# A change to a kernel

A Trainium2 kernel in raw Bass. Each change is traced through the code before it is run; then its result is given, and at the end why.

## The inputs

From the reference program:

~~~python
D_MODEL = 1024
BATCH = 1
SEQ = 256
DEPTH = 2
N_MIXERS = 2
N_A = (DEPTH + 1) // 2
N_B = DEPTH // 2
LRU_WIDTH = D_MODEL
N_LRU_BLOCKS = 4
LRU_BLOCK = LRU_WIDTH // N_LRU_BLOCKS
CONV_WIDTH = 4
LRU_C = 8.0
A_MIN = 0.9
A_MAX = 0.999
HEAD_DIM = 64
N_HEADS = D_MODEL // HEAD_DIM
Q_BLOCK = 128
D_FF = int(math.ceil(8 * D_MODEL / 3 / 256)) * 256
RMS_EPS = 1e-6
DEPTH_2 = 1
MOBA_HEADS = 8
MOBA_HEAD_DIM = 64
MOBA_WIDTH = MOBA_HEADS * MOBA_HEAD_DIM
MOBA_BLOCK = 256
MOBA_TOPK = 3
MOBA_QCHUNK = 128
HGRN_HEADS = 4
HGRN_KDIM = 128
HGRN_VDIM = 128
HGRN_WIDTH = HGRN_HEADS * HGRN_VDIM
HGRN_CHUNK = 64
LOG_DECAY_MASK = -1e4
EXP_CLIP = 30.0
REL_BUCKETS = 32
REL_MAX_DIST = 2048
PLE_DIM = 256
NEG_INF = -1e30
IN_COLS = (MOBA_WIDTH,) * 4 + (HGRN_HEADS * HGRN_KDIM,) * 2 + (HGRN_WIDTH,) * 2 + (D_MODEL,) * 2
IN_WIDTH = sum(IN_COLS)
_drawn_inputs = setup_inputs
def setup_inputs(seed=0):
    out = dict(first_inputs(seed))
    for name, value in second_inputs(seed + 1).items():
        if name != "x":
            out[name + "_2"] = value
    return out
def setup_inputs(seed=0):
    import zlib
    import numpy as np
    out = dict(_drawn_inputs(seed))
    spreads = {}
    factors = {'lru_gate_b': 8.0,
     'q_norm_gain_2': 8.0,
     'k_norm_gain_2': 8.0,
     'hgrn_out_gain_2': 4.085,
     'rel_bias_2': 5.824}
    for name, (base, spread) in spreads.items():
        noise = np.random.default_rng([zlib.crc32(name.encode()), seed]).standard_normal(out[name].shape)
        drawn = base * np.exp(spread * noise) if base else spread * noise
        out[name] = jnp.asarray(drawn.astype(out[name].dtype))
    for name, factor in factors.items():
        out[name] = (out[name] * factor).astype(out[name].dtype)
    return out
~~~

## The kernel

This version passes the check below. Parts that the changes do not touch are left out, as marked.

~~~python
from contextlib import ExitStack
import concourse.bass as bass
from concourse import mybir
F32 = mybir.dt.float32
F32R = mybir.dt.float32r
U32 = mybir.dt.uint32
ALU = mybir.AluOpType
ACT = mybir.ActivationFunctionType
P = 128
S = 256
D = 1024
DT = D // P
FF = 2816
PAIR = 2 * S
# ... lines 15 to 18 left out
AHEAD = 3
EPS = 1e-6
MASKED = -1e30
LRU_C = 8.0
# ... lines 23 to 29 left out
STAGES = {}
_c = _b = 0
for _name, _n, _banks in (
    ("rec_a", 3, 1), ("gates_a", 1, 4), ("rec_b", 1, 1), ("branch_a", 1, 1), ("gates_b", 1, 4),
    ("branch_b", 3, 1), ("lru_out", 4, 1),
    ("ffn_in0", 22, 1), ("ffn_out0", 11, 0), ("qkv", 12, 1), ("attn_out", 4, 1),
    ("ffn_in1", 22, 1), ("ffn_out1", 11, 0), ("mix_in", 24, 1), ("up_a", 2, 2), ("up_b", 2, 2),
    ("out2", 4, 1), ("ple", 1, 4), ("ple_gate", 4, 1),
):
    STAGES[_name] = (_c, _n, _b)
# ... lines 40 to 42 left out
ROWS_A = (("mix_norm", 16), ("ffn_norm", 16), ("final_norm", 8), ("b_in", 16), ("conv_w", 32),
# ... lines 44 to 46 left out
COL = {}
_r = 0
for _name, _n in ROWS_A + ROWS_B:
    COL[_name] = _r
    _r += _n
N_A = sum(n for _, n in ROWS_A)
# ... lines 53 to 59 stand in the diff
    _r += _n
N_CONST = _r
MIX_ORDER = (0, 1, 2, 3, 4, 5, 10, 11, 8, 9, 12, 13, 6, 7, 14, 15, 16, 17, 18, 19, 20, 21, 22, 23)
def at(i, step, base):
    return base if i is None else i * step + base
def build(nc, t, out):
    ctx = ExitStack()
    with ctx:
        def sb(name, shape, dt=F32):
            return ctx.enter_context(nc.sbuf_tensor(name, shape, dt))
        def sem(name):
            return ctx.enter_context(nc.semaphore(name))
# ... lines 72 to 74 left out
        const = sb("const", [P, N_CONST])
# ... lines 76 to 83 left out
        par = sb("par", [P, N_A + N_B])
        small = sb("small", [P, 104])
# ... lines 86 to 89 left out
        x_tok = over("x_tok", 0, [P, 2, D])
        prow = over("prow", 17, [P, 2, P])
        bucket_bias = over("bucket_bias", 65, [8, 384])
        recp = over("recp", 8, [P, DT, S + 3])
        rc = over("rc", 17, [P, 4, PAIR])
# ... lines 95 to 101 left out
        yhi = over("yhi", 65, [P, DT, S], F32R)
        ylo = over("ylo", 0, [P, DT, S], F32R)
        p_tok = over("p_tok", 74, [P, 2, S])
# ... lines 105 to 142 left out
        bias = over("bias", 54, [P, 8, S])
# ... lines 144 to 154 left out
        bank = [ctx.enter_context(nc.psum_tensor(f"bank{n}", [P, PAIR], F32)) for n in range(8)]
        bias_dram = nc.dram_tensor("bias_scratch", (8, 384), F32, kind="Internal").ap()
        def cst(name, n=128):
            return const[:, CONST[name]:CONST[name] + n]
        ident = cst("ident")
        c8, nc8, lbv, omlb = small[:, 0:8], small[:, 8:16], small[:, 16:20], small[:, 20:24]
        sp_a, sp_b = small[:, 24:32], small[:, 32:40]
        lb_a, lb_b = small[:, 40:44], small[:, 44:48]
        eps = small[:, 48:49]
        q_gain = small[:, 49:50]
# ... lines 165 to 187 stand in the diff
        z_mm, z_read, l_ready, nl_ready, s_mm, arg_ready, w_ready, pv_mm, o_hi, o_lo = map(
            sem, ("z_mm", "z_read", "l_ready", "nl_ready", "s_mm", "arg_ready", "w_ready",
                  "pv_mm", "o_hi", "o_lo"))
        bias_mm, bias_read, msq, mss, msd, mn_ready = map(
            sem, ("bias_mm", "bias_read", "msq", "mss", "msd", "mn_ready"))
        sc_mm, sc_read, nm_ready, p_exp, p_ready, pt_mm, pt_read, mpv_mm, mpv_read = map(
            sem, ("sc_mm", "sc_read", "nm_ready", "p_exp", "p_ready", "pt_mm", "pt_read",
                  "mpv_mm", "mpv_read"))
        gate_sig, ya_ready, ya_hi, ya_lo = map(sem, ("gate_sig", "ya_ready", "ya_hi", "ya_lo"))
        f_in, f_ready, k_sig, lv_sub, lv_exp, lv_ready, lv_mm, lv_read = map(
            sem, ("f_in", "f_ready", "k_sig", "lv_sub", "lv_exp", "lv_ready", "lv_mm", "lv_read"))
# ... lines 199 to 203 left out
        dve_own, act_own = sem("dve_own"), sem("act_own")
        w_in = t["lru_w_in"][0].rearrange("(k p) (c n) -> c p k n", p=P, n=S)
# ... lines 206 to 220 left out
        def _(sp):
            def load(i, c, src):
                slot = c % RAWS
                if i is not None or c >= RAWS:
                    sp.wait_ge(lo_dve, at(i, 4, c - RAWS + 1))
                    sp.wait_ge(lo_pool, at(i, 4, c - RAWS + 1))
                n = src.shape[-1]
                if len(src.shape) == 4:
                    for g in range(2):
                        sp.dma_start(raw[:, slot, g * HALF:(g + 1) * HALF].rearrange("p (k n) -> p k n", n=n),
                                     src[:, g]).then_inc(raw_full[slot], 16)
# ... lines 232 to 240 stand in the diff
                for c in range(2):
                    load(None, c0 + c, w_ffn_in[layer, c % 2, 0])
                with sp.Fori(0, 5) as i:
# ... lines 244 to 247 left out
                with sp.Fori(0, 2) as i:
                    for j in range(4):
# ... lines 250 to 257 stand in the diff
                (0, "final_norm", t["final_norm"].rearrange("(t p) -> t p", p=P)),
                (0, "b_in", t["lru_b_in"][0].rearrange("(t p) -> t p", p=P)),
                (0, "conv_w", t["lru_conv_w"][0].rearrange("j (t p) -> (j t) p", p=P)),
                (0, "conv_b", t["lru_conv_b"][0].rearrange("(t p) -> t p", p=P)),
                (0, "gate_b", t["lru_gate_b"][0].rearrange("g (t p) -> (g t) p", p=P)),
                (1, "lam", t["lru_lambda"][0].rearrange("(t p) -> t p", p=P)),
                (1, "b_out", t["lru_b_out"][0].rearrange("(t p) -> t p", p=P)),
                (1, "norm_gain", t["norm_gain_2"][0].rearrange("(t p) -> t p", p=P)),
# ... lines 266 to 272 stand in the diff
                r0 = COL[name] - N_A
# ... lines 274 to 280 stand in the diff
            stage("gates_b", lambda c: w_gate[1])
            stage("branch_b", lambda c: w_in[1 + c])
            stage("lru_out", lambda c: w_lru_out[c])
            ffn(0)
            stage("qkv", lambda c: w_qkv[c % 3, c // 3])
# ... lines 286 to 300 left out
        def _(pool):
# ... lines 302 to 310 left out
            def branch_cube(c):
                pool.wait_ge(br_cube, c + 1)
                nc.gpsimd.tensor_tensor(gsq[:, c % 2, :], gsq[:, c % 2, :], gel[:, c, :], ALU.mult)\
                    .then_inc(br_in, 1)
            def gated_input(n):
                pool.wait_ge(ig_ready, n + 1)
                nc.gpsimd.tensor_tensor(ig[:, n, :], ig[:, n, :], rc[:, n, :], ALU.mult)\
                    .then_inc(ix_ready, 1)
            for c in range(12):
                lo(None, c)
                if c == 8:
                    gated_input(0)
                    gated_input(1)
                    branch_square(0)
                if c == 9:
# ... lines 326 to 334 stand in the diff
            for c in range(CHUNKS // 4 * 4, CHUNKS):
                lo(None, c)
        @block.tensor
        def _(pe):
# ... lines 339 to 369 left out
            def columns(i, c, b, hi, lo, k_tiles=DT, cols=S, tok=False):
                chunk_ready(i, c)
                for q in range(cols // S):
                    pe.wait_ge(banks_read, at(i, 4, b + q + 1))
                    dst = bank[(b + q) % 4]
                    for m in range(2):
                        for k in range(k_tiles):
                            ends = dict(start=k == 0, stop=k == k_tiles - 1)
                            d = dst[:, m * S:(m + 1) * S]
                            if tok:
                                last = product_tok(d, c % RING, k * cols, hi[:, k, m * P:(m + 1) * P],
                                                   lo[:, k, m * P:(m + 1) * P], **ends)
                            else:
                                last = product(d, c % RING, k * cols + q * S + m * P, hi[:, k, :],
                                               lo[:, k, :], **ends)
                last.then_inc(chunk_done, 1)
            def statistics(n):
                pe.wait_ge(ss_done, n + 1)
                nc.tensor.matmul(bank[7][:, 0:S], cst("mean_d"), ssum[:, 0:S], start=True, stop=False)
                nc.tensor.matmul(bank[7][:, 0:S], cst("mean_d"), ssum[:, S:], start=False, stop=True)\
                    .then_inc(mean_ready, 1)
            def token_factors(n, k):
                pe.wait_ge(rs_ready, n + 1)
                for m in range(2):
                    last = nc.tensor.matmul(bank[7][:, m:m + 1], rs[0:1, m * P:(m + 1) * P],
# ... lines 395 to 414 stand in the diff
                                 const[0:33, CONST["bucket"]:CONST["bucket"] + 384],
                                 start=True, stop=True).then_inc(bkt_t, 1)
                pe.wait_ge(s_p, 16)
# ... lines 418 to 421 left out
                last.then_inc(p_t, 1)
            def gates(name, n0):
                c, _, b0 = STAGES[name]
                chunk_ready(None, c)
                for q in range(4):
                    n = n0 + q % 2
                    if q < 2:
                        pe.wait_ge(rc_lo, n + 1)
                    pe.wait_ge(banks_read, b0 + q + 1)
# ... lines 431 to 434 left out
                                           rclo[:, 2 * n + k, :], k == 0, k == 1)
                    last.then_inc(gate_mm if q < 3 else chunk_done, 1)
# ... lines 437 to 442 stand in the diff
            gates("gates_a", 0)
            for name in ("rec_b", "branch_a"):
                columns(None, STAGES[name][0], STAGES[name][2], xhi, xlo)
            gates("gates_b", 2)
            c0, _, b0 = STAGES["branch_b"]
            for c in range(3):
# ... lines 449 to 458 stand in the diff
                columns_first(c0, b0, xhi, xlo, x_lo, 4 * n)
                statistics(n)
                columns(None, c0 + 1, b0 + 1, xhi, xlo)
# ... lines 462 to 465 left out
                def rows(i, c, hi, lo, first, final):
# ... lines 467 to 507 left out
                    nc.tensor.matmul(bank[4 + n][:, 0:S], cst("suffix"), nl[:, n, 0:S],
                                     start=True, stop=False)
                    nc.tensor.matmul(bank[4 + n][:, P:S], cst("neg"), nl[:, n, S:384],
                                     start=False, stop=True)
                    nc.tensor.matmul(bank[4 + n][:, S:384], cst("suffix"), nl[:, n, S:384],
                                     start=True, stop=True).then_inc(s_mm, 1)
# ... lines 514 to 539 left out
            c0a, _, b0a = STAGES["attn_out"]
# ... lines 541 to 555 left out
                nc.tensor.matmul(bank[4 + n][:, :], cst("anti"),
                                 bias_rev[:, 2 * n:2 * n + 2, :].rearrange("p a n -> p (a n)"),
                                 start=True, stop=True).then_inc(bias_mm, 1)
# ... lines 559 to 561 left out
            def head_squares(kind):
                pe.wait_ge(msq, kind + 1)
                src = (e_even, qe)[kind]
# ... lines 565 to 689 left out
        def _(act):
            own = [0]
            def link(ins):
                own[0] += 1
                ins.then_inc(act_own, 1)
                act.wait_ge(act_own, own[0])
            def split(i, c):
                gate_chunks = sum(g <= c and g % RAWS == c % RAWS for g in
                                  (STAGES["gates_a"][0], STAGES["gates_b"][0]))
                act.wait_ge(raw_full[c % RAWS], at(i, 32, 16 * (c // RAWS + 1 + gate_chunks)))
                act.wait_ge(chunk_done, at(i, 4, c + 1))
                nc.scalar.activation(whi[:, c % RING, :], raw[:, c % RAWS, :], ACT.Copy)\
                    .then_inc(hi_done, 1)
            def ahead(c):
                if c + AHEAD < CHUNKS:
                    split(None, c + AHEAD)
# ... lines 706 to 719 left out
            def norm_pair(n, xn, j):
                act.wait_ge(xg_ready, 4 * xn + j + 1)
                nc.scalar.activation(pair(xhi, j), xg[:, j % 2, :], ACT.Copy).then_inc(x_hi, 1)
                norm_square(n, j)
            def norm_root(n):
# ... lines 725 to 745 stand in the diff
            def gate_sigmoids(name, n0):
                c, _, b0 = STAGES[name]
                act.wait_ge(banks_read, b0 - 1 + 5)
                for q in range(4):
                    if q < 3:
                        act.wait_ge(gate_mm, 3 * (n0 // 2) + q + 1)
                    else:
                        act.wait_ge(chunk_done, c + 5)
                    n = n0 + q % 2
                    for m in range(2):
                        cols = slice(m * S, (m + 1) * S)
                        f = COL["gate_b"] + DT * (q // 2) + 2 * n + m
                        ins = nc.scalar.activation((rg, ig)[q // 2][:, n, cols],
                                                   bank[(b0 + q) % 4][:, cols], ACT.Sigmoid,
                                                   bias=par[:, f:f + 1])
                    ins.then_inc(banks_read, 1)
# ... lines 762 to 767 stand in the diff
                                         scale=nc8[:, f:f + 1]).then_inc(a_ready, 1)
                for f in range(2 * n0, 2 * n0 + 4):
                    cols = slice(f % 2 * S, (f % 2 + 1) * S)
                    if f == 2 * n0:
                        act.wait_ge(a_ready, 4 * n0 + 4)
                    nc.scalar.activation(rg[:, f // 2, cols], rg[:, f // 2, cols], ACT.Tanh,
                                         scale=c8[:, f:f + 1]).then_inc(a_ready, 1)
            def gate_root(n0):
                for n in (n0, n0 + 1):
                    act.wait_ge(m2_ready, n + 1)
                    nc.scalar.activation(rg[:, n, :], rg[:, n, :], ACT.Sqrt).then_inc(mult_ready, 1)
            def branch_square(c):
                act.wait_ge(br_z, c + 1)
                nc.scalar.activation(gsq[:, c % 2, :], gel[:, c, :], ACT.Square).then_inc(br_sq, 1)
            def branch_tanh(c):
                act.wait_ge(br_in, c + 1)
                nc.scalar.activation(gsq[:, c % 2, :], gsq[:, c % 2, :], ACT.Tanh, scale=GELU_IN)\
                    .then_inc(br_tanh, 1)
# ... lines 786 to 797 stand in the diff
            ahead(STAGES["gates_a"][0])
            rec_hi(2)
            act.wait_ge(bkt_done, 1)
# ... lines 801 to 806 stand in the diff
            gate_root(0)
            ahead(STAGES["gates_b"][0])
# ... lines 809 to 835 stand in the diff
                c0, _, b0 = STAGES[f"ffn_in{layer}"]
                def gated(i, c, q, par_q):
                    split(i, c0 + c + AHEAD)
                    act.wait_ge(banks_read, at(i, 4, b0 + c + 5))
# ... lines 840 to 891 left out
            act.wait_ge(bkt_out, 16)
            src = bass.AP(bias_dram.tensor, 0, [[1, P], [384, 8], [1, S]])
# ... lines 894 to 902 stand in the diff
                norm_square(4, j)
            norm_root(4)
# ... lines 905 to 908 left out
            def sigmoid_to_tmp(c, src):
                act.wait_ge(banks_read, b0 + c + 5)
                nc.scalar.activation(xg[:, c % 2, :], src, ACT.Sigmoid).then_inc(gate_sig, 1)
            def head_square(kind):
                act.wait_ge(banks_read, b0 + 2 * kind + 2 + 4)
                src, dst = ((mq, e_even), (mk, qe))[kind]
# ... lines 915 to 923 left out
            def moba_exp(g):
                act.wait_ge(nm_ready, g + 1)
                for n in range(4):
                    for m, (s0, s1) in enumerate(((0, S), (S, 384))):
                        col = 2 * n + m
                        ins = nc.scalar.activation(pp_[:, n, s0:s1], pp_[:, n, s0:s1], ACT.Exp,
                                                   bias=nmx[:, col:col + 1],
# ... lines 931 to 942 left out
            def decay_ln():
                for n in range(HGRN_HEADS):
                    nc.scalar.activation(lf_b[:, n * S:(n + 1) * S], lf_b[:, n * S:(n + 1) * S], ACT.Ln,
                                         scale=lbv[:, n:n + 1], bias=1.0)
# ... lines 947 to 1029 left out
        def _(dve):
            own = [0]
            def mark(ins):
                own[0] += 1
                ins.then_inc(dve_own, 1)
                return own[0]
            def link(ins):
                dve.wait_ge(dve_own, mark(ins))
            def split(i, c):
                dve.wait_ge(hi_done, at(i, 4, c + 1))
                nc.vector.tensor_tensor(wlo[:, c % RING, :HALF], raw[:, c % RAWS, :HALF],
                                        whi[:, c % RING, :HALF].bitcast(F32), ALU.subtract)\
                    .then_inc(lo_dve, 1)
            def ahead(c):
                if c + AHEAD < CHUNKS:
                    split(None, c + AHEAD)
# ... lines 1046 to 1049 left out
            def col(name, n=0):
                return par[:, COL[name] + n:COL[name] + n + 1]
            def norm_gain(n, xn, j, gain):
# ... lines 1053 to 1061 left out
            def norm_lo(xn, j):
                dve.wait_ge(x_hi, 4 * xn + j + 1)
                nc.vector.tensor_tensor(pair(xlo, j), xg[:, j % 2, :], pair(xhi, j).bitcast(F32),
                                        ALU.subtract).then_inc(x_lo, 1)
            def norm_sum(n, j):
                dve.wait_ge(sq_ready, 4 * n + j + 1)
                if j:
                    if j > 1:
                        dve.wait_ge(ss_acc, 3 * n + j - 1)
                    nc.vector.tensor_tensor(ssum[:, :], ssum[:, :], sq[:, j % 2, :], ALU.add)\
                        .then_inc(ss_acc, 1)
                    if j == 3:
                        dve.wait_ge(ss_acc, 3 * n + 3)
                        dve.sem_inc(ss_done, 1)
            def norm_factor(n):
                dve.wait_ge(sd_ready, n + 1)
                link(nc.vector.reciprocal(rs[:, 0:S], sq[:, 0, 0:S]))
                nc.vector.tensor_copy(rs[:, S:], rs[:, 0:S]).then_inc(rs_ready, 1)
                dve.wait_ge(rs_ready, n + 1)
            def token_factors(k):
# ... lines 1082 to 1096 stand in the diff
                    .then_inc(banks_read, 1)
# ... lines 1098 to 1127 stand in the diff
                                    -1.0, None, ALU.mult)
            taps = [par[:, COL["conv_w"] + n * DT:COL["conv_w"] + (n + 1) * DT] for n in range(4)]
            link(nc.vector.tensor_tensor(conv_bias, taps[0], taps[1], ALU.add))
            link(nc.vector.tensor_tensor(conv_bias, conv_bias, taps[2], ALU.add))
            link(nc.vector.tensor_tensor(conv_bias, conv_bias, taps[3], ALU.add))
# ... lines 1133 to 1135 left out
            def recurrent(name, c, j):
                c0, _, b0 = STAGES[name]
                dve.wait_ge(banks_read, b0 + c - 1 + 5)
                dve.wait_ge(chunk_done, c0 + c + 5)
                nc.vector.tensor_tensor(recp[:, 2 * j:2 * j + 2, 3:],
                                        bank[(b0 + c) % 4][:, :].rearrange("p (a n) -> p a n", a=2),
                                        rs[:, :].rearrange("p (a n) -> p a n", a=2), ALU.mult)\
# ... lines 1143 to 1167 stand in the diff
                dve.wait_ge(rc_hi, j + 1)
                nc.vector.tensor_tensor(pair(rclo, j), rc[:, j, :], pair(rchi, j).bitcast(F32),
                                        ALU.subtract).then_inc(rc_lo, 1)
            def branch(name, c, j):
                c0, _, b0 = STAGES[name]
                dve.wait_ge(banks_read, b0 + c - 1 + 5)
                evacuate(None, c0 + c, b0 + c, gel[:, j, :])
                read(b0 + c)
                for m in range(2):
                    z = gel[:, j, m * S:(m + 1) * S]
                    ins = nc.vector.tensor_scalar(z, z, col("b_in", 2 * j + m), None, ALU.add)
                ins.then_inc(br_z, 1)
            def branch_poly(j):
                dve.wait_ge(br_sq, j + 1)
                nc.vector.tensor_scalar(gsq[:, j % 2, :], gsq[:, j % 2, :], GELU_CUBE, 1.0,
                                        ALU.mult, ALU.add).then_inc(br_cube, 1)
            def branch_cube(j):
                dve.wait_ge(br_cube, j + 1)
                nc.vector.tensor_tensor(gsq[:, j % 2, :], gsq[:, j % 2, :], gel[:, j, :], ALU.mult)\
                    .then_inc(br_in, 1)
            def branch_gelu(j):
                dve.wait_ge(br_tanh, j + 1)
                link(nc.vector.scalar_tensor_tensor(out=gel[:, j, :], in0=gsq[:, j % 2, :], scalar=1.0,
                                                    in1=gel[:, j, :], op0=ALU.add, op1=ALU.mult))
# ... lines 1192 to 1198 left out
            def scan(n):
# ... lines 1200 to 1202 left out
                for m in range(2):
                    cols = slice(m * S, (m + 1) * S)
# ... lines 1205 to 1207 left out
            def output(n):
                nc.vector.scalar_tensor_tensor(out=rc[:, n, :], in0=gel[:, n, :], scalar=0.5,
                                               in1=ig[:, n, :], op0=ALU.mult, op1=ALU.mult)\
                    .then_inc(y_ready, 1)
            def output_lo(n):
                dve.wait_ge(y_ready, n + 1)
                dve.wait_ge(y_hi, n + 1)
                nc.vector.tensor_tensor(pair(ylo, n), rc[:, n, :], pair(yhi, n).bitcast(F32),
                                        ALU.subtract).then_inc(y_lo, 1)
            c0 = STAGES["rec_a"][0]
            for c in range(3):
                ahead(c0 + c)
                if c:
                    conv_lo(c - 1)
# ... lines 1222 to 1227 stand in the diff
            conv_lo(2)
            dve.wait_ge(p_hi, 1)
            nc.vector.tensor_tensor(whole(plo), bank[6][:, :], whole(phi).bitcast(F32),
                                    ALU.subtract).then_inc(p_lo, 1)
# ... lines 1232 to 1238 left out
            branch("branch_a", 0, 0)
            ahead(STAGES["gates_b"][0])
            branch_poly(0)
            scan(0)
# ... lines 1243 to 1279 stand in the diff
                    ins = nc.vector.scalar_tensor_tensor(
                        out=h[:, j, cols], in0=bank[(b0l + j) % 4][:, cols],
# ... lines 1282 to 1288 stand in the diff
                c0, _, b0 = STAGES[f"ffn_in{layer}"]
                def gated(i, c, q, par_q):
                    split(i, c0 + c + AHEAD)
# ... lines 1292 to 1294 left out
                    dve.wait_ge(banks_read, at(i, 4, b0 + c + 5))
# ... lines 1296 to 1298 left out
                    dve.wait_ge(banks_read, at(i, 4, b0 + c + 6))
# ... lines 1300 to 1320 left out
                dve.wait_ge(chunk_done, c0 + 10 + 5)
            def ffn_residual(layer):
                def update(j):
                    nc.vector.tensor_tensor(h[:, j, :], bank[4 + j][:, :], h[:, j, :], ALU.add)\
                        .then_inc(acc_read, 1)
# ... lines 1326 to 1332 stand in the diff
                for n in heads:
                    dve.wait_ge(z_mm, 4 * g + HEAD_ORDER.index(n) + 1)
                    nc.vector.tensor_tensor(zz[:, n, :], bank[4 + n][:, 0:384], cst("causal", 384), ALU.add)\
# ... lines 1336 to 1360 left out
            for g in range(GROUPS):
                for q in range(3):
# ... lines 1363 to 1377 left out
                    if q == 2:
                        if g == 0:
                            token_factors(0)
                        dve.wait_ge(chunk_done, c + 5)
# ... lines 1382 to 1384 left out
                        ins.then_inc(banks_read, 1)
            c0a, _, b0a = STAGES["attn_out"]
            logits_out(GROUPS - 1)
            ahead(c0a)
            neg_log_fail(GROUPS - 1)
# ... lines 1390 to 1402 stand in the diff
                if j:
                    norm_sum(4, j - 1)
            norm_sum(4, 3)
            for n in range(4):
                dve.wait_ge(bias_mm, n + 1)
                nc.vector.tensor_copy(pair(bias, n), bank[4 + n][:, :]).then_inc(bias_read, 1)
            norm_factor(4)
            def final_norm(j):
                for m in range(2):
                    cols = slice(m * S, (m + 1) * S)
                    ins = nc.vector.scalar_tensor_tensor(
# ... lines 1414 to 1420 stand in the diff
                dve.wait_ge(gate_sig, k)
                link(nc.vector.tensor_tensor(tensor[:, j, :], tensor[:, j, :], xg[:, c % 2, :], ALU.mult))
            def token_values(c, dst, c_cols):
                dve.wait_ge(chunk_done, c0 + c + 5)
# ... lines 1425 to 1428 left out
                ins.then_inc(banks_read, 1)
            def head_norm(kind):
                src, den, gain = ((mq, e_even, q_gain), (mk, qe, col("k_gain")))[kind]
# ... lines 1432 to 1487 left out
            def level_factors(j):
# ... lines 1489 to 1492 left out
                if LEVELS[j] == P:
                    def half(x, a):
# ... lines 1495 to 1499 left out
                for dst, x, y in pairs:
                    ins = nc.vector.tensor_tensor(dst, x, y, ALU.mult)
# ... lines 1502 to 1516 left out
            for c in range(24):
# ... lines 1518 to 1570 left out
                if c == 14:
# ... lines 1572 to 1576 left out
                    for n in range(2):
                        ins = nc.vector.tensor_tensor(ya[:, n, :], ya[:, n, :], ag[:, n, :], ALU.mult)
# ... lines 1579 to 1590 left out
            for n in range(HGRN_HEADS):
                cols = slice(n * S, (n + 1) * S)
                ins = nc.vector.scalar_tensor_tensor(
# ... lines 1594 to 1597 left out
            for n in range(2):
                cols = slice(n * PAIR, (n + 1) * PAIR)
                nc.vector.tensor_tensor(ke[:, cols], ke[:, cols], bg[:, n, :], ALU.mult).then_inc(yb_ready, 1)
            for n in range(2):
                cols = slice(n * PAIR, (n + 1) * PAIR)
# ... lines 1603 to 1707 left out
~~~

## The check

Each version is built for the chip and then run in the instruction-level simulator with its race detector on. The run must end, and the outputs must be finite and agree with the reference within bounds. A version can fail by a data race, a semaphore race, a deadlock, NaN or inf, wrong values, a read of memory that it has not written, or a refusal by the build. The simulator fills memory that was never written with NaN and refuses most reads of bytes that still belong to an earlier tile. The race detector takes semaphore waits and drains, with what follows from them, as order. Queue order serves between TensorE's matmuls and transposes, except in the row-tile case below; on another engine it does not order a compute instruction's write after an earlier compute instruction's read, whatever the distance. It also counts as data races, when nothing orders them, two engines on one PSUM bank and 32-partition quadrant, reads included; two matmuls from different row tiles of one tiling mode into one bank and quadrant; and two Pool instructions in which different Q7 cores both read or both write the same 16 partitions, the cores being counted from each operand's start partition. A wait on an engine's compute instruction covers its earlier compute instructions. Most reads of SBUF or PSUM bytes last written under another tensor's name are refused, padding included.

## Change 1, to the kernel above

~~~diff
--- before.py
+++ after.py
@@ -53,7 +53,7 @@
 N_B = sum(n for _, n in ROWS_B)
 CONST = {}
 _r = 0
-for _name, _n in (("ident", 128), ("anti", 128), ("suffix", 128), ("neg", 128), ("mean_d", 128),
+for _name, _n in (("ident", 128), ("mean_d", 128), ("anti", 128), ("suffix", 128), ("neg", 128),
                   ("mean_head", 128), ("mean_v", 128), ("causal", 384), ("levels", 8 * 128),
                   ("bucket", 384)):
     CONST[_name] = _r
@@ -165,23 +165,24 @@
         relb = small[0:33, 84:92]
         conv_bias = small[:, 92:100]
         mx, nmx, sm, rsm = (small[:, 52 + 8 * n:60 + 8 * n] for n in range(4))
-        s_ident, s_x, s_par, s_const, s_p, s_relb = map(
-            sem, ("ident_in", "x_in", "par_in", "const_in", "p_in", "relb_in"))
+        s_x = [sem(f"x_in{n}") for n in range(2)]
+        s_ident, s_gain, s_par, s_const, s_p, s_relb = map(
+            sem, ("ident_in", "gain_in", "par_in", "const_in", "p_in", "relb_in"))
         raw_full = [sem(f"raw_full{n}") for n in range(RAWS)]
         hi_done, lo_dve, lo_pool = map(sem, ("hi_done", "lo_dve", "lo_pool"))
         chunk_done = sem("chunk_done")
         banks_read = sem("banks_read")
-        par_t, par_done, relb_pad, bkt_t, bkt_done, bkt_out, bias_in, p_t, p_hi, p_lo = map(
-            sem, ("par_t", "par_done", "relb_pad", "bkt_t", "bkt_done", "bkt_out", "bias_in", "p_t", "p_hi",
+        gain_t, gain_done, par_t, par_done, relb_pad, bkt_t, bkt_done, bkt_out, bias_in, p_t, p_hi, p_lo = map(
+            sem, ("gain_t", "gain_done", "par_t", "par_done", "relb_pad", "bkt_t", "bkt_done", "bkt_out", "bias_in", "p_t", "p_hi",
                   "p_lo"))
         xg_ready, x_hi, x_lo, sq_ready, ss_acc, ss_done, mean_ready, sd_ready, rs_ready = map(
             sem, ("xg_ready", "x_hi", "x_lo", "sq_ready", "ss_acc", "ss_done", "mean_ready",
                   "sd_ready", "rs_ready"))
         rst_ready, rst_read = map(sem, ("rst_ready", "rst_read"))
-        sp_abs, rc_ready, rc_hi, rc_lo, br_z, br_sq, br_cube, br_in, br_tanh = map(
-            sem, ("sp_abs", "rc_ready", "rc_hi", "rc_lo", "br_z", "br_sq", "br_cube", "br_in", "br_tanh"))
-        gate_mm, a_ready, m2_ready, ig_ready, ix_ready, mult_ready, y_ready, y_hi, y_lo = map(
-            sem, ("gate_mm", "a_ready", "m2_ready", "ig_ready", "ix_ready", "mult_ready", "y_ready",
+        sp_abs, tap_ready, rc_ready, rc_hi, rc_lo, br_z, br_sq, br_cube, br_in, br_tanh = map(
+            sem, ("sp_abs", "tap_ready", "rc_ready", "rc_hi", "rc_lo", "br_z", "br_sq", "br_cube", "br_in", "br_tanh"))
+        lru_const, gate_mm, a_ready, m2_ready, ig_ready, ix_ready, mult_ready, y_ready, y_hi, y_lo = map(
+            sem, ("lru_const", "gate_mm", "a_ready", "m2_ready", "ig_ready", "ix_ready", "mult_ready", "y_ready",
                   "y_hi", "y_lo"))
         sig_ready, silu_ready, act_ready, g_hi, g_lo, acc_read = map(
             sem, ("sig_ready", "silu_ready", "act_ready", "g_hi", "g_lo", "acc_read"))
@@ -232,9 +233,9 @@
                     return
                 sp.dma_start(raw[:, slot, :].rearrange("p (k n) -> p k n", n=n), src)\
                     .then_inc(raw_full[slot], 16)
-            def stage(name, src):
+            def stage(name, src, first=0, end=None):
                 c0, n, _ = STAGES[name]
-                for c in range(n):
+                for c in range(first, n if end is None else end):
                     load(None, c0 + c, src(c))
             def ffn(layer):
                 c0 = STAGES[f"ffn_in{layer}"][0]
@@ -250,8 +251,11 @@
                         load(i, c0 + 1 + j, w_ffn_out[layer, i * 4 + (1 + j)])
                 for c in (9, 10):
                     load(None, c0 + c, w_ffn_out[layer, c])
-            sp.dma_start(ident, t["consts"][:, 0:128]).then_inc(s_ident, 16)
-            sp.dma_start(x_tok[:, :, :], t["x"][0].rearrange("(a p) d -> p a d", p=P)).then_inc(s_x, 16)
+            x_in = t["x"][0].rearrange("(a p) d -> p a d", p=P)
+            sp.dma_start(const[:, 0:256], t["consts"][:, 0:256]).then_inc(s_ident, 16)
+            for half in range(2):
+                cols = slice(half * D // 2, (half + 1) * D // 2)
+                sp.dma_start(x_tok[:, :, cols], x_in[:, :, cols]).then_inc(s_x[half], 16)
             rows = (
                 (0, "mix_norm", t["mix_norm"].rearrange("l (t p) -> (l t) p", p=P)),
                 (0, "ffn_norm", t["ffn_norm"].rearrange("l (t p) -> (l t) p", p=P)),
@@ -266,7 +270,9 @@
                 (1, "lb", t["hgrn_lb_logits_2"][0].rearrange("(t p) -> t p", p=P)),
                 (1, "hgrn_gain", t["hgrn_out_gain_2"][0].rearrange("(t p) -> t p", p=P)),
             )
-            for tile, name, src in rows:
+            sp.dma_start(prow[0:16, 0, :], rows[0][2]).then_inc(s_gain, 16)
+            stage("rec_a", lambda c: w_in[4 + c], 0, 2)
+            for tile, name, src in rows[1:]:
                 r0 = COL[name] - tile * N_A
                 sp.dma_start(prow[r0:r0 + src.shape[0], tile, :], src).then_inc(s_par, 16)
             for name in ("q_gain", "k_gain"):
@@ -274,7 +280,11 @@
                 for half in range(2):
                     sp.dma_start(prow[r0:r0 + 1, 1, 64 * half:64 * half + 64],
                                  t[name[0] + "_norm_gain_2"]).then_inc(s_par, 16)
-            stage("rec_a", lambda c: w_in[4 + c])
+            sp.dma_start(const[:, 256:], t["consts"][:, 256:]).then_inc(s_const, 16)
+            sp.dma_start(small[0:32, 84:92], t["rel_bias_2"]).then_inc(s_relb, 16)
+            sp.dma_start(p_tok[:, :, :], t["p_2"][0, 0].rearrange("(a p) d -> p a d", p=P))\
+                .then_inc(s_p, 16)
+            stage("rec_a", lambda c: w_in[4 + c], 2)
             stage("gates_a", lambda c: w_gate[0])
             stage("rec_b", lambda c: w_in[7])
             stage("branch_a", lambda c: w_in[0])
@@ -326,9 +336,9 @@
                     branch_cube(0)
                 if c == 10:
                     gated_input(2)
+                    gated_input(3)
                     branch_square(1)
                     branch_cube(1)
-                    gated_input(3)
             with pool.Fori(3, CHUNKS // 4) as i:
                 for j in range(4):
                     lo(i, j)
@@ -395,20 +405,25 @@
                                             ident[0:1, 0:1], start=True, stop=True)
                 last.then_inc(rst_ready, 1)
             pe.wait_ge(s_ident, 16)
-            pe.wait_ge(s_x, 16)
             for j in range(4):
+                pe.wait_ge(s_x[j // 2], 16)
                 for m in range(2):
                     for a in range(2):
                         f0 = (2 * j + m) * P
                         last = nc.tensor.transpose(bank[j][:, m * S + a * P:m * S + (a + 1) * P],
                                                    x_tok[:, a, f0:f0 + P], ident)
                 last.then_inc(chunk_done, 1)
-            pe.wait_ge(s_par, 16 * 16)
-            nc.tensor.transpose(bank[4][:, 0:N_A], prow[0:N_A, 0, :], ident[0:N_A, 0:N_A])
-            nc.tensor.transpose(bank[4][:, N_A:N_A + N_B], prow[0:N_B, 1, :], ident[0:N_B, 0:N_B])\
-                .then_inc(par_t, 1)
-            pe.wait_ge(s_const, 16)
+                if j == 1:
+                    pe.wait_ge(s_gain, 16)
+                    nc.tensor.transpose(bank[4][:, 0:16], prow[0:16, 0, :], ident[0:16, 0:16])\
+                        .then_inc(gain_t, 1)
+            def parameters():
+                pe.wait_ge(s_par, 16 * 15)
+                nc.tensor.transpose(bank[6][:, 0:N_A], prow[0:N_A, 0, :], ident[0:N_A, 0:N_A])
+                nc.tensor.transpose(bank[6][:, N_A:N_A + N_B], prow[0:N_B, 1, :], ident[0:N_B, 0:N_B])\
+                    .then_inc(par_t, 1)
             def table_and_p():
+                pe.wait_ge(s_const, 16)
                 pe.wait_ge(s_relb, 16)
                 pe.wait_ge(relb_pad, 1)
                 nc.tensor.matmul(bank[5][0:8, 0:384], relb,
@@ -437,6 +452,7 @@
             c0, _, b0 = STAGES["rec_a"]
             columns_first(c0, b0, xhi, xlo, x_lo, 0)
             statistics(0)
+            parameters()
             columns(None, c0 + 1, b0 + 1, xhi, xlo)
             table_and_p()
             columns(None, c0 + 2, b0 + 2, xhi, xlo)
@@ -449,10 +465,9 @@
                 columns(None, c0 + c, b0 + c, xhi, xlo)
             c0, _, b0 = STAGES["lru_out"]
             for k0, k1 in ((0, 6), (6, 8)):
-                for c in range(2):
+                for c in range(3):
                     columns_part(c0 + c, b0 + c, yhi, ylo, k0, k1, y_lo, 0)
-            for c in range(2, 4):
-                columns(None, c0 + c, b0 + c, yhi, ylo)
+            columns(None, c0 + 3, b0 + 3, yhi, ylo)
             def ffn(layer):
                 c0, _, b0 = STAGES[f"ffn_in{layer}"]
                 n = 1 + 2 * layer
@@ -725,21 +740,13 @@
                 act.wait_ge(mean_ready, n + 1)
                 nc.scalar.activation(sq[:, 0, 0:S], bank[7][:, 0:S], ACT.Sqrt, bias=eps)\
                     .then_inc(sd_ready, 1)
-            act.dma_start(const[:, 128:], t["consts"][:, 128:]).then_inc(s_const, 16)
-            act.dma_start(small[0:32, 84:92], t["rel_bias_2"]).then_inc(s_relb, 16)
-            act.dma_start(p_tok[:, :, :], t["p_2"][0, 0].rearrange("(a p) d -> p a d", p=P))\
-                .then_inc(s_p, 16)
             for j in range(4):
                 norm_pair(0, 0, j)
-            for c in range(AHEAD):
+                if j == 1:
+                    split(None, 0)
+            for c in range(1, AHEAD):
                 split(None, c)
             norm_root(0)
-            lam = par[:, COL["lam"]:COL["lam"] + 8]
-            act.wait_ge(par_done, 1)
-            link(nc.scalar.activation(sp_a, lam, ACT.Abs))
-            link(nc.scalar.activation(sp_a, sp_a, ACT.Exp, scale=-1.0))
-            link(nc.scalar.activation(sp_a, sp_a, ACT.Ln, bias=1.0))
-            nc.scalar.activation(lb_b, lb_a, ACT.Exp).then_inc(sp_abs, 1)
             def rec_hi(j):
                 act.wait_ge(rc_ready, j + 1)
                 nc.scalar.activation(pair(rchi, j), rc[:, j, :], ACT.Copy).then_inc(rc_hi, 1)
@@ -762,6 +769,7 @@
                 act.wait_ge(banks_read, b0 + 3 + 5)
                 act.sem_inc(ig_ready, 2)
             def gate_decay(n0):
+                act.wait_ge(lru_const, 1)
                 for f in range(2 * n0, 2 * n0 + 4):
                     cols = slice(f % 2 * S, (f % 2 + 1) * S)
                     nc.scalar.activation(av[:, f // 2, cols], rg[:, f // 2, cols], ACT.Exp,
@@ -786,12 +794,30 @@
             def y_hi_of(n):
                 act.wait_ge(y_ready, n + 1)
                 nc.scalar.activation(pair(yhi, n), rc[:, n, :], ACT.Copy).then_inc(y_hi, 1)
+            def last_tap(name, c, j):
+                act.wait_ge(banks_read, STAGES[name][2] + c + 5)
+                for m in range(2):
+                    f = 2 * j + m
+                    tap = COL["conv_w"] + 3 * DT + f
+                    ins = nc.scalar.activation(rc[:, j, m * S:(m + 1) * S], recp[:, f, 3:3 + S],
+                                               ACT.Identity, bias=conv_bias[:, f:f + 1],
+                                               scale=par[:, tap:tap + 1])
+                ins.then_inc(tap_ready, 1)
             c0 = STAGES["rec_a"][0]
             ahead(c0)
+            last_tap("rec_a", 0, 0)
+            lam = par[:, COL["lam"]:COL["lam"] + 8]
+            act.wait_ge(par_done, 1)
+            link(nc.scalar.activation(sp_a, lam, ACT.Abs))
+            link(nc.scalar.activation(sp_a, sp_a, ACT.Exp, scale=-1.0))
+            nc.scalar.activation(lb_b, lb_a, ACT.Exp)
+            nc.scalar.activation(sp_a, sp_a, ACT.Ln, bias=1.0).then_inc(sp_abs, 1)
+            rec_hi(0)
             ahead(c0 + 1)
-            rec_hi(0)
+            last_tap("rec_a", 1, 1)
             ahead(c0 + 2)
             rec_hi(1)
+            last_tap("rec_a", 2, 2)
             act.wait_ge(p_t, 1)
             nc.scalar.activation(phi[:, :, :].rearrange("p a n -> p (a n)"), bank[6][:, :],
                                  ACT.Copy).then_inc(p_hi, 1)
@@ -801,6 +827,7 @@
             act.dma_start(bias_dram, bucket_bias[:, :]).then_inc(bkt_out, 16)
             gate_sigmoids("gates_a", 0)
             ahead(STAGES["rec_b"][0])
+            last_tap("rec_b", 0, 3)
             gate_decay(0)
             ahead(STAGES["branch_a"][0])
             rec_hi(3)
@@ -809,27 +836,27 @@
             gate_sigmoids("gates_b", 2)
             c0 = STAGES["branch_b"][0]
             ahead(c0)
+            branch_tanh(0)
             gate_decay(2)
             ahead(c0 + 1)
-            branch_tanh(0)
-            branch_tanh(1)
-            gate_root(2)
             act.wait_ge(bkt_out, 16)
             y_hi_of(0)
+            gate_root(2)
             branch_square(2)
+            branch_tanh(1)
             ahead(c0 + 2)
             branch_tanh(2)
             y_hi_of(1)
             ahead(STAGES["lru_out"][0])
+            y_hi_of(2)
             branch_square(3)
             branch_tanh(3)
-            y_hi_of(2)
             y_hi_of(3)
             c0 = STAGES["lru_out"][0]
             for c in range(4):
-                if c:
-                    ahead(c0 + c)
                 norm_pair(1, 1, c)
+                if c in (0, 2, 3):
+                    ahead(c0 + (1, 0, 2, 3)[c])
             def ffn(layer):
                 n = 1 + 2 * layer
                 norm_root(n)
@@ -894,9 +921,11 @@
             act.dma_start(bias_rev[:, :, :], src).then_inc(bias_in, 16)
             c0 = STAGES["attn_out"][0]
             for c in range(4):
-                if c:
-                    ahead(c0 + c)
                 norm_pair(3, 3, c)
+                if c == 0:
+                    ahead(c0 + 1)
+            for c in (2, 3):
+                ahead(c0 + c)
             ffn(1)
             for j in range(4):
                 act.wait_ge(acc_read, 4 + j + 1)
@@ -1082,15 +1111,17 @@
                 dve.wait_ge(rst_ready, k + 1)
                 nc.vector.tensor_copy(rs_tok[:, :], bank[7][:, 0:2]).then_inc(rst_read, 1)
                 dve.wait_ge(rst_read, k + 1)
-            def norm(n, xn, gain, update):
+            def norm(n, xn, gain, update, splits):
                 for j in range(4):
                     update(j)
                     norm_gain(n, xn, j, gain)
                     if j:
-                        norm_lo(xn, j - 1)
                         norm_sum(n, j - 1)
-                norm_lo(xn, 3)
-                norm_sum(n, 3)
+                    norm_lo(xn, j)
+                    if j == 3:
+                        norm_sum(n, 3)
+                    for c in splits[j]:
+                        split(None, c)
             def evacuate(i, c, b, dst, op=None):
                 dve.wait_ge(chunk_done, at(i, 4, c + 5))
                 nc.vector.tensor_tensor(dst, bank[b % 4][:, :], rs[:, :], ALU.mult)\
@@ -1098,30 +1129,35 @@
             def read(b):
                 dve.wait_ge(banks_read, b + 5)
             nc.vector.memset(eps, EPS)
-            for j in range(4):
-                dve.wait_ge(chunk_done, j + 1)
-                nc.vector.tensor_copy(h[:, j, :], bank[j][:, :]).then_inc(banks_read, 1)
+            def take_x(j):
+                if j == 0:
+                    for n in range(4):
+                        if n == 2:
+                            dve.wait_ge(gain_t, 1)
+                            nc.vector.tensor_copy(par[:, 0:16], bank[4][:, 0:16]).then_inc(gain_done, 1)
+                        dve.wait_ge(chunk_done, n + 1)
+                        nc.vector.tensor_copy(h[:, n, :], bank[n][:, :]).then_inc(banks_read, 1)
+                    dve.wait_ge(gain_done, 1)
+                dve.wait_ge(banks_read, j + 1)
+            norm(0, 0, COL["mix_norm"], take_x, ((), (0,), (), (1, 2)))
             dve.wait_ge(par_t, 1)
-            link(nc.vector.tensor_copy(par[:, :], bank[4][:, 0:N_A + N_B]))
+            link(nc.vector.tensor_copy(par[:, 16:], bank[6][:, 16:N_A + N_B]))
             link(nc.vector.tensor_tensor(lb_a, par[:, COL["lb"]:COL["lb"] + 4],
                                          par[:, COL["lb"]:COL["lb"] + 4], ALU.subtract))
             nc.vector.memset(small[32:33, 84:92], MASKED).then_inc(relb_pad, 1)
             nc.vector.tensor_scalar(q_gain, col("q_gain"), 0.125, None, ALU.mult).then_inc(par_done, 1)
-            dve.wait_ge(par_done, 1)
-            norm(0, 0, COL["mix_norm"], lambda j: dve.wait_ge(banks_read, j + 1))
-            for c in range(AHEAD):
-                split(None, c)
             norm_factor(0)
-            lam = par[:, COL["lam"]:COL["lam"] + 8]
-            dve.wait_ge(sp_abs, 1)
-            link(nc.vector.tensor_scalar(sp_b, lam, -1.0, 0.0, ALU.mult, ALU.max))
-            link(nc.vector.tensor_tensor(sp_b, sp_b, sp_a, ALU.add))
-            nc.vector.tensor_scalar(c8, sp_b, LRU_C, None, ALU.mult)
-            link(nc.vector.tensor_scalar(nc8, sp_b, -LRU_C, None, ALU.mult))
-            link(nc.vector.reciprocal(lb_a, lb_b))
-            link(nc.vector.tensor_tensor(lb_a, lb_a, lb_b, ALU.mult))
-            link(nc.vector.tensor_tensor(lbv, lb_a, lb_a, ALU.subtract))
-            link(nc.vector.tensor_scalar(omlb, lbv, -1.0, 1.0, ALU.mult, ALU.add))
+            def lru_constants():
+                lam = par[:, COL["lam"]:COL["lam"] + 8]
+                dve.wait_ge(sp_abs, 1)
+                link(nc.vector.tensor_scalar(sp_b, lam, -1.0, 0.0, ALU.mult, ALU.max))
+                link(nc.vector.tensor_tensor(sp_b, sp_b, sp_a, ALU.add))
+                nc.vector.tensor_scalar(c8, sp_b, LRU_C, None, ALU.mult)
+                link(nc.vector.tensor_scalar(nc8, sp_b, -LRU_C, None, ALU.mult))
+                link(nc.vector.reciprocal(lb_a, lb_b))
+                link(nc.vector.tensor_tensor(lb_a, lb_a, lb_b, ALU.mult))
+                link(nc.vector.tensor_tensor(lbv, lb_a, lb_a, ALU.subtract))
+                nc.vector.tensor_scalar(omlb, lbv, -1.0, 1.0, ALU.mult, ALU.add).then_inc(lru_const, 1)
             b_rec = par[:, COL["b_in"] + DT:COL["b_in"] + 2 * DT]
             nc.vector.tensor_scalar(recp[:, :, 0:3],
                                     b_rec.rearrange("p (f o) -> p f o", o=1).broadcast_to([P, DT, 3]),
@@ -1143,25 +1179,21 @@
                     .then_inc(banks_read, 1)
                 read(b0 + c)
             def convolve(j):
-                for tap in (3, 2, 1, 0):
+                dve.wait_ge(tap_ready, j + 1)
+                for tap in (2, 1, 0):
                     marks = []
                     for m in range(2):
                         f = 2 * j + m
                         dst = rc[:, j, m * S:(m + 1) * S]
-                        w = col("conv_w", tap * DT + f)
-                        if tap == 3:
-                            marks.append(mark(nc.vector.tensor_scalar(
-                                dst, recp[:, f, tap:tap + S], w, conv_bias[:, f:f + 1], ALU.mult,
-                                ALU.add)))
+                        if tap < 2:
+                            dve.wait_ge(dve_own, before[m])
+                        ins = nc.vector.scalar_tensor_tensor(
+                            out=dst, in0=recp[:, f, tap:tap + S], scalar=col("conv_w", tap * DT + f),
+                            in1=dst, op0=ALU.mult, op1=ALU.add)
+                        if tap == 0 and m == 1:
+                            ins.then_inc(rc_ready, 1)
                         else:
-                            dve.wait_ge(dve_own, before[m])
-                            ins = nc.vector.scalar_tensor_tensor(
-                                out=dst, in0=recp[:, f, tap:tap + S], scalar=w, in1=dst,
-                                op0=ALU.mult, op1=ALU.add)
-                            if tap == 0 and m == 1:
-                                ins.then_inc(rc_ready, 1)
-                            else:
-                                marks.append(mark(ins))
+                            marks.append(mark(ins))
                     before = marks
             def conv_lo(j):
                 dve.wait_ge(rc_ready, j + 1)
@@ -1222,6 +1254,8 @@
                 recurrent("rec_a", c, c)
                 convolve(c)
                 if c == 1:
+                    lru_constants()
+                if c == 2:
                     dve.wait_ge(bkt_t, 1)
                     nc.vector.tensor_copy(bucket_bias[:, :], bank[5][0:8, 0:384]).then_inc(bkt_done, 1)
             ahead(STAGES["gates_a"][0])
@@ -1243,37 +1277,35 @@
             scan(1)
             c0 = STAGES["branch_b"][0]
             ahead(c0)
+            branch_gelu(0)
+            output(0)
             branch("branch_b", 0, 1)
             one_less_a2(2)
             one_less_a2(3)
             ahead(c0 + 1)
             branch_poly(1)
-            branch_gelu(0)
-            output(0)
+            output_lo(0)
+            branch("branch_b", 1, 2)
             scan(2)
-            branch("branch_b", 1, 2)
             scan(3)
+            branch_poly(2)
+            branch_gelu(1)
+            branch_cube(2)
+            output(1)
             ahead(c0 + 2)
-            branch_poly(2)
-            branch_cube(2)
-            branch_gelu(1)
-            output(1)
-            output_lo(0)
             branch_gelu(2)
             output(2)
             output_lo(1)
+            branch("branch_b", 2, 3)
             ahead(STAGES["lru_out"][0])
-            branch("branch_b", 2, 3)
+            output_lo(2)
             branch_poly(3)
             branch_cube(3)
-            output_lo(2)
             branch_gelu(3)
             output(3)
             output_lo(3)
             c0l, _, b0l = STAGES["lru_out"]
             def lru_residual(j):
-                if j:
-                    ahead(c0l + j)
                 dve.wait_ge(chunk_done, c0l + j + 5)
                 for m in range(2):
                     cols = slice(m * S, (m + 1) * S)
@@ -1282,7 +1314,8 @@
                         scalar=col("b_out", 2 * j + m), in1=h[:, j, cols], op0=ALU.add, op1=ALU.add)
                 ins.then_inc(banks_read, 1)
                 read(b0l + j)
-            norm(1, 1, COL["ffn_norm"], lru_residual)
+            nxt = c0l + AHEAD
+            norm(1, 1, COL["ffn_norm"], lru_residual, ((), (nxt + 1,), (nxt + 2,), (nxt + 3,)))
             def ffn(layer):
                 n = 1 + 2 * layer
                 norm_factor(n)
@@ -1326,7 +1359,7 @@
                     dve.wait_ge(acc_read, 4 * layer + j + 1)
                 return update
             ffn(0)
-            norm(2, 2, COL["mix_norm"] + DT, ffn_residual(0))
+            norm(2, 2, COL["mix_norm"] + DT, ffn_residual(0), ((), (), (), ()))
             norm_factor(2)
             c0, _, b0 = STAGES["qkv"]
             def masked_logits(g, heads):
@@ -1390,13 +1423,12 @@
             exponents(GROUPS - 1)
             outputs(GROUPS - 1)
             def attn_residual(j):
-                if j:
-                    ahead(c0a + j)
                 dve.wait_ge(chunk_done, c0a + j + 5)
                 nc.vector.tensor_tensor(h[:, j, :], bank[(b0a + j) % 4][:, :], h[:, j, :], ALU.add)\
                     .then_inc(banks_read, 1)
                 read(b0a + j)
-            norm(3, 3, COL["ffn_norm"] + DT, attn_residual)
+            nxt = c0a + AHEAD
+            norm(3, 3, COL["ffn_norm"] + DT, attn_residual, ((), (nxt + 1,), (), (nxt + 2, nxt + 3)))
             ffn(1)
             for j in range(4):
                 ffn_residual(1)(j)
@@ -1414,7 +1446,7 @@
                         out=h[:, j, cols], in0=h[:, j, cols], scalar=col("final_norm", 2 * j + m),
                         in1=rs[:, 0:S], op0=ALU.mult, op1=ALU.mult)
                 link(ins)
-            norm(5, 4, COL["norm_gain"], final_norm)
+            norm(5, 4, COL["norm_gain"], final_norm, ((), (), (), ()))
             norm_factor(5)
             c0, _, b0 = STAGES["mix_in"]
             def silu(c, tensor, j, k):
~~~

### Trace

1. Hunks in order.
 - CONST: `mean_d` moves to columns 128:256.
 - Semaphores: `s_x` becomes two; `s_gain`, `gain_t`, `gain_done`, `tap_ready`, `lru_const` are new.
 - SP: x loads in halves, `mix_norm` rows load first, `rec_a` chunks 0-1 go early, and const, rel_bias and p move from ACT to SP.
 - Pool: `gated_input(3)` goes ahead of `branch_square(1)`.
 - PE: gain transpose into bank 4, `parameters()` into bank 6, three split `lru_out` chunks.
 - ACT: early `split(0)`, new `last_tap` writing `rc`, later softplus, reordered branch work and `ahead`.
 - DVE: `norm` with `splits`, `take_x`, `lru_constants`, `convolve` from tap 2, reordered branches, `norm` callers.

2. Constants. `const[:, 0:256]` arrives under `s_ident`, which PE waits for first; it holds `ident` and `mean_d`, all that the x, gain and parameter transposes and `statistics(0)` use. The rest arrives under `s_const`, awaited at the top of `table_and_p()` before `bucket`. The code that fills `t["consts"]` is left out; every printed use other than SP's two loads goes through `CONST`.

3. x halves. Half 0 covers columns 0:512. For j=0,1, `f0` is at most 384 and ends at 512, under `s_x[0]`; j=2,3 use `s_x[1]`. Closed.

4. Parameter rows. One of 16 DMAs now counts on `s_gain`, so `s_par` needs 16*15. `rows[0]` is `mix_norm`, tile 0, COL 0, 16 rows. `parameters()` reads rows 0:16 again; PE already waited for `s_gain`. DVE copies `par[:, 0:16]` from bank 4 after `gain_t` and waits `gain_done` before the first gain. The other columns come from bank 6 after `par_t`. Closed.

5. Does `table_and_p()` overwrite bank 6 while DVE reads parameters? The transposes of p that ACT reads from bank 6 are preceded by `pe.wait_ge(relb_pad, 1)`. DVE raises `relb_pad` after the linked copy out of bank 6, so the read has finished. Bank 4 is not written again nearby; PE is on banks 2 and 3 while DVE reads it.

6. Start, for deadlock. DVE `take_x(0)` drains banks 0-3 with `gain_t` between 1 and 2; PE raises `gain_t` after j=1 without needing DVE. `norm` now calls `norm_lo(j)` at once, needing `x_hi` j+1. ACT's pair j comes after square j-1; sums through j-1 precede `norm_lo(j)` on DVE, so a buffer wait in the square is served. ACT splits chunk 0 after pair 1, DVE at j=1. ACT splits 1 and 2 after pair 3, before `norm_root`; DVE does so at j=3 after `norm_sum(0,3)`. `chunk_done` targets 1, 2, 3 come from the x transposes. PE then gets `ss_done`, and `par_t` follows. No cycle.

7. `last_tap`. It waits `banks_read` >= b0+c+5: 5, 6, 7 for rec_a and 12 for rec_b (4+7+1). Those are exactly the increments of `recurrent`. DVE issues the linked `par` copy and the `conv_bias` work before `recurrent`, and a wait on an engine's compute instruction covers its earlier compute instructions. Lines 1133 to 1135 are left out, yet they too stand before it. Input `recp[:, f, 3:3+S]` is what `recurrent` wrote.

8. Is `rc` (17 KiB) overwriting live `prow` (17 KiB, 1 KiB)? PE's last `prow` read raises `par_t`, DVE waits for it before `recurrent`, and ACT waits for `recurrent`. Ordered. DVE waits `tap_ready` j+1 before tap 2; `before` is set by the first pass and tested only for tap < 2. The arithmetic is the old multiply-add with the same weight and bias; Identity computes scale*in+bias with per-partition operands, as the Trainium skill's ScalarE page describes.

9. rec_a trips. c=0: ACT split 3, tap 0; DVE split 3, recurrent, convolve. ACT then waits `par_done`, raised before `norm_factor(0)`, and does softplus, `rec_hi(0)`, split 4, tap 1. DVE c=1: split 4, `conv_lo(0)`, recurrent, convolve, `lru_constants` with `sp_abs` already reachable. c=2: split 5, `conv_lo(1)` needs `rec_hi(1)`, which ACT issues before tap 2. `bkt_t` comes before PE's third chunk. ACT then meets `p_t`. Everything advances.

10. Softplus: the Exp on `sp_a` is linked before Ln reads it, and `sp_abs` on Ln also covers the earlier `lb_b` Exp. `gate_decay` waits `lru_const`, whose instruction follows both `c8` and `nc8`. The lost DVE waits on `par_done` and `omlb` are replaced by later links before their use.

11. rec_b: could ACT stand at tap 3 while DVE wants `gate_decay(0)` first? DVE lines 1232 to 1238 are left out. The printed pieces show `recurrent` needing only sigmoids, `banks_read` 11, and chunk 4. Whether an `a_ready` wait stands before it cannot be seen; this stays a residual doubt.

12. Shared counters. `br_sq` is raised by Pool for 0, 1 and ACT for 2, 3. ACT's square 2 waits `br_z` 3, after DVE `branch_poly(1)`, which waited `br_sq` 2. `br_in` comes from Pool for 0, 1 and DVE for 2, 3: `branch_cube(2)` now follows `branch_gelu(1)`, which waits tanh 1 and hence `br_in` 2. Both orders hold.

13. `gsq` slots: square 2 reuses slot 0 after gelu 0; square 3 reuses slot 1 after gelu 1 through `br_z` 4. Each `output(n)` follows a linked gelu covering `scan(n)`.

14. Branch schedule. DVE: split 10, gelu 0, output 0, branch 1, one_less 2 and 3, split 11, poly 1, lo 0, branch 2, scans 2 and 3. ACT: split 10, tanh 0, decay 2, split 11, `bkt_out`, y_hi 0, root 2, square 2, tanh 1. Pool at c=10 needs hi 11 and `ig_ready` 4, both ready, and gives ix 3 and 4 and square 1. Next DVE: poly 2, gelu 1, cube 2, output 1, split 12, gelu 2, output 2, lo 1, branch 3, split 13, lo 2. ACT: split 12, tanh 2, y_hi 1, split 13, y_hi 2, square 3, tanh 3, y_hi 3. Each wait finds its producer ahead.

15. Overlays: `yhi` at 65 still follows `bkt_out`. `ylo` at 0 is now written before scans 2 and 3; the placements of `av` and `rg` are left out, so an overlap there cannot be tested. gates_b has finished by then, through chunk 7's `chunk_done`.

16. lru_out: a third open bank, b=18, is bank 2, beside banks 0 and 1. Its prior use, b=14, is read at count 19, the wait of b+1. Chunk 12 is split before `y_lo` 3 is raised. Ring slots 10%4, 11%4, 12%4 differ. Chunk 13 comes last and bank 3 needs count 20, from branch 3.

17. norm(1): ACT splits 14 after pair 0, 15 after pair 2, 16 after pair 3; DVE at j=1, 2, 3. `chunk_done` 15, 16, 17 come from chunks 10-12, independent of these splits. norm(3): ACT splits c0a+4 after pair 0 and c0a+5, +6 after pair 3; DVE at j=1 and j=3. No chunk is skipped or doubled.

18. Weighing: no fault is met. The riskiest new access is ACT's write of `rc[:, j]` over `prow` and its read of `recp`; `act.wait_ge(banks_read, STAGES[name][2] + c + 5)` closes it. Remaining doubt lies in unseen overlays and DVE lines. The forecast is a pass.

Verdict before the run: it passes the check (chance of passing: 86 in 100).

### Result

The version passed the check.

## Why change 1 passed

A near version failed with a semaphore race:

~~~text
SemaphoreRace: PE (I-670) waits for semaphore $101 x_in >= 16, which can be met by SP (I-118) (incremented it to 16) and also by SP (I-119) (incremented it to 32): on hardware the wait may pass after either.
~~~

From that version to this one:

~~~diff
--- before.py
+++ after.py
@@ -166,6 +166,7 @@
         conv_bias = small[:, 92:100]
         mx, nmx, sm, rsm = (small[:, 52 + 8 * n:60 + 8 * n] for n in range(4))
-        s_ident, s_x, s_gain, s_par, s_const, s_p, s_relb = map(
-            sem, ("ident_in", "x_in", "gain_in", "par_in", "const_in", "p_in", "relb_in"))
+        s_x = [sem(f"x_in{n}") for n in range(2)]
+        s_ident, s_gain, s_par, s_const, s_p, s_relb = map(
+            sem, ("ident_in", "gain_in", "par_in", "const_in", "p_in", "relb_in"))
         raw_full = [sem(f"raw_full{n}") for n in range(RAWS)]
         hi_done, lo_dve, lo_pool = map(sem, ("hi_done", "lo_dve", "lo_pool"))
@@ -255,5 +256,5 @@
             for half in range(2):
                 cols = slice(half * D // 2, (half + 1) * D // 2)
-                sp.dma_start(x_tok[:, :, cols], x_in[:, :, cols]).then_inc(s_x, 16)
+                sp.dma_start(x_tok[:, :, cols], x_in[:, :, cols]).then_inc(s_x[half], 16)
             rows = (
                 (0, "mix_norm", t["mix_norm"].rearrange("l (t p) -> (l t) p", p=P)),
@@ -406,5 +407,5 @@
             pe.wait_ge(s_ident, 16)
             for j in range(4):
-                pe.wait_ge(s_x, 16 * (j // 2 + 1))
+                pe.wait_ge(s_x[j // 2], 16)
                 for m in range(2):
                     for a in range(2):
@@ -1289,6 +1290,6 @@
             scan(3)
             branch_poly(2)
+            branch_gelu(1)
             branch_cube(2)
-            branch_gelu(1)
             output(1)
             ahead(c0 + 2)
~~~

The easiest place to break was the split of the x load. SP now issues two DMAs, and PE begins transposing after the first.

In the near version both did `.then_inc(s_x, 16)`, and PE waited `16 * (j // 2 + 1)`, so 16 for j=0 and 1. The message says PE's wait on `x_in` >= 16 can be met by SP (I-118) and also by SP (I-119). Either half could satisfy it while the other was missing. The message supplies the rule. The Trainium skill's DMA page agrees: completion is not FIFO per issuing engine, and two DMAs in flight on one semaphore can mix their counts.

Here `.then_inc(s_x[half], 16)` and `pe.wait_ge(s_x[j // 2], 16)` leave each wait one producer. Columns 0:512 serve j=0 and 1, and 512:1024 serve j=2 and 3.

The near version also ran `branch_cube(2)` before `branch_gelu(1)`. DVE's increment of `br_in` then had no printed order after Pool's `branch_cube(1)` or after ACT's wait for 2, so that wait was likely exposed too (not run; the message names only `x_in`). With `branch_gelu(1)` first, its wait on `br_tanh` 2 implies `br_in` 2. The `mix_norm` load likewise has its own `s_gain`. The 15 remaining row DMAs share `s_par`, but PE waits for their whole sum.

On a chip. No chip run of this version is shown, and a pass in the simulator leaves that open.

The trace in hindsight. The forecast was right. Step 3 cleared the deciding spot by matching columns to `s_x[0]` and `s_x[1]`, but never said that one shared semaphore would let either DMA meet the wait. Step 12 gave the real order for `br_in` and `br_sq`. The last step ranked the `rc` write first instead of these. Recounted: 16 row DMAs, one on `s_gain`; `last_tap` waits 5, 6, 7 and 12; bank 2 free at 19, bank 3 at 20. Step 16's ring slots take RING as 4, which is not printed. Steps 11 and 15 left open DVE lines and overlays that are left out; the pass settles both for the simulator only.

To carry over. When one DMA is split so that a consumer can start after the first part, check that each partial wait has its own semaphore, or that each increment it does not count is ordered after the wait or after the increments it counts. When an engine's steps are reordered, check the same for counters that two engines raise.
